# A change to a kernel

A Trainium2 kernel in raw Bass. Each change is traced through the code before it is run; then its result is given, and at the end why.

## The inputs

From the reference program:

~~~python
D_MODEL = 1024
BATCH = 1
SEQ = 512
DEPTH = 2
DEC_BATCH = 8
DEC_SEQ = 1
PAST_LEN = 4096
PAGE_SIZE = 128
MIX_WIDTH = D_MODEL
A_WIDTH = MIX_WIDTH // 2
B_WIDTH = MIX_WIDTH - A_WIDTH
HEAD_DIM = 128
A_HEADS = A_WIDTH // HEAD_DIM
B_HEADS = B_WIDTH // HEAD_DIM
CONV_W = 4
CHUNK = 64
ROPE_BASE = 10000.0
EPS = 1e-6
L2_EPS = 1e-6
FF_RAW = -(-8 * D_MODEL // 3)
D_FF = -(-FF_RAW // 256) * 256
IN_SIZES = (3 * A_WIDTH, A_WIDTH, A_HEADS, A_HEADS, B_WIDTH, B_WIDTH, B_WIDTH, B_WIDTH)
IN_WIDTH = sum(IN_SIZES)
kernel_name = "hybrid_gdn_retention_decoder_step"
_drawn_inputs = setup_inputs
def setup_inputs(seed: int = 0) -> dict:
    key = jax.random.key(seed)
    ks = jax.random.split(key, 20)
    f32 = jnp.float32
    nrm = lambda k, s, sc: jax.random.normal(k, s, f32) * sc
    return {
        "x_prompt": nrm(ks[0], (BATCH, SEQ, D_MODEL), 1.0),
        "x_sample": nrm(ks[1], (DEC_BATCH, DEC_SEQ, D_MODEL), 1.0),
        "state_conv": nrm(ks[2], (DEPTH, DEC_BATCH, CONV_W - 1, 3 * A_WIDTH), 1.0),
        "state_gdn": nrm(ks[3], (DEPTH, DEC_BATCH, A_HEADS, HEAD_DIM, HEAD_DIM), 0.5),
        "state_ret": nrm(ks[4], (DEPTH, DEC_BATCH, B_HEADS, HEAD_DIM, HEAD_DIM), 1.0),
        "w_in": nrm(ks[5], (DEPTH, D_MODEL, IN_WIDTH), D_MODEL ** -0.5),
        "conv_w": nrm(ks[6], (DEPTH, CONV_W, 3 * A_WIDTH), CONV_W ** -0.5),
        "a_log": jnp.log(jax.random.uniform(ks[7], (DEPTH, A_HEADS), f32, 1.0, 16.0)),
        "dt_bias": nrm(ks[8], (DEPTH, A_HEADS), 0.1),
        "gdn_norm_w": 1.0 + nrm(ks[9], (DEPTH, HEAD_DIM), 0.02),
        "ret_norm_w": 1.0 + nrm(ks[10], (DEPTH, HEAD_DIM), 0.02),
        "w_out": nrm(ks[11], (DEPTH, MIX_WIDTH, D_MODEL), MIX_WIDTH ** -0.5),
        "norm_mix_pre": 1.0 + nrm(ks[12], (DEPTH, D_MODEL), 0.02),
        "norm_mix_post": 1.0 + nrm(ks[13], (DEPTH, D_MODEL), 0.02),
        "norm_ffn_pre": 1.0 + nrm(ks[14], (DEPTH, D_MODEL), 0.02),
        "norm_ffn_post": 1.0 + nrm(ks[15], (DEPTH, D_MODEL), 0.02),
        "w_gate_up": nrm(ks[16], (DEPTH, D_MODEL, 2 * D_FF), D_MODEL ** -0.5),
        "w_down": nrm(ks[17], (DEPTH, D_FF, D_MODEL), D_FF ** -0.5),
    }
def setup_inputs(seed=0):
    import zlib
    import numpy as np
    out = dict(_drawn_inputs(seed))
    spreads = {}
    factors = {}
    for name, (base, spread) in spreads.items():
        noise = np.random.default_rng([zlib.crc32(name.encode()), seed]).standard_normal(out[name].shape)
        drawn = base * np.exp(spread * noise) if base else spread * noise
        out[name] = __import__('jax').numpy.asarray(drawn.astype(out[name].dtype))
    for name, factor in factors.items():
        out[name] = (out[name] * factor).astype(out[name].dtype)
    return out
~~~

## The kernel

This version passes the check below. Parts that the changes do not touch are left out, as marked.

~~~python
import math
import concourse.bass as bass
import numpy as np
from concourse import mybir
from contextlib import ExitStack
def trunk(nc, xT, w_slabs, w_ba, w_rows, dt_bias, a_log, conv_hist, state_gdn, state_ret, c_f32, c_rope,
          c_mask, yT, conv_tail, gdn_prompt, ret_prompt, gdn_sample, ret_sample, a_tmp, x_tmp):
    fp32 = mybir.dt.float32
    fp32r = mybir.dt.float32r
    bf16 = mybir.dt.bfloat16
    ALU = mybir.AluOpType
    ACT = mybir.ActivationFunctionType
    P = 128
    KT = 8
    H = 4
    NB = 8
    CW = 4
    QKV = 3 * H
    FT = 22
# ... lines 20 to 22 left out
    NC = 4
    SEQ = NC * P
    HALF = 2 * P
    NBH = NB // 2
    HC = HALF + NBH
# ... lines 28 to 33 stand in the diff
    NG = NC + NB
    NS, NW = 2, 3
# ... lines 36 to 38 left out
    C_ID, C_ONE, C_LE, C_GT = 0, P, 2 * P, 3 * P
    C_GQ = 4 * P
    C_GV = C_GQ + NC * H
    C_GQ2 = C_GV + NC * H
    C_GEND = C_GQ2 + NC * H
# ... lines 44 to 50 stand in the diff
    R_RN = R_GN + 1
    NR = R_RN + 1
    WIN = CW - 1 + SEQ
# ... lines 54 to 57 left out
    with ctx:
        def sb(name, shape, dt=fp32):
            return ctx.enter_context(nc.sbuf_tensor(name, shape, dt))
# ... lines 61 to 63 left out
        cf = sb("cf", [P, NCF])
        mask = sb("mask", [P, LEVELS, P], bf16)
# ... lines 66 to 79 left out
        beta = sb("beta", [P, NG, H])
# ... lines 81 to 85 left out
        c2 = sb("c2", [P, NC, H])
# ... lines 87 to 92 stand in the diff
        tailT = sb("tailT", [P, QKV, TAIL])
        oD = sb("oD", [P, 2 * H, NB])
        sqd = sb("sqd", [P, 2 * H, NB])
# ... lines 96 to 99 left out
        dn = sb("dn", [P, 2 * H, NB])
# ... lines 101 to 109 left out
        G_F = H * 2 * HC
        U = H * P
        HF = 2 * HC
# ... lines 113 to 117 left out
        A0 = UP0 + 4 * HF
        def at(name, where, off, shape, dt=fp32):
            return nc.alloc_sbuf_tensor_at(name, shape, dt, offset=where + 4 * off)
# ... lines 121 to 130 left out
        vT = at("vT", A0, o, [P, H, SEQ])
# ... lines 132 to 135 left out
        qT = at("qT", A0, o, [P, H, SEQ])
        o += H * SEQ
        rT = at("rT", A0, o, [P, QKV, SEQ])
# ... lines 139 to 145 stand in the diff
        gatesB = at("gatesB", A0, o, [P, H, 2, HC])
        mT0 = at("mT0", A0, o, [P, H, 2, HC])
        o += G_F
# ... lines 149 to 151 left out
        conv = at("conv", A0, o + 2 * (RAW + 1), [P, 2, CONV_N])
        gatesZ = at("gatesZ", A0, o, [P, H, 2, HC])
        assert 4 * HF <= 2 * (RAW + 1 + CONV_N) and G_F <= 2 * (RAW + 1 + CONV_N)
# ... lines 155 to 165 stand in the diff
        bv = at("bv", A0, o, [P, NC, H, P])
        o += NC * U
        S = at("S", A0, o, [P, H, P])
# ... lines 169 to 175 left out
        up = at("up", A0, 2 * FT * HF + HF, [P, 2, HC])
# ... lines 177 to 180 left out
        PS = ctx.enter_context(nc.psum_tensor("PS", [P, 8, 512], fp32))
        def bank4(i):
            return PS[:, i, :].rearrange("p (h n) -> p h n", h=H)
        def pj(slot):
            return PS[:, 2 * slot:2 * slot + 2, 0:HC]
        B_BA, B_G, B_ST, B_SD, B_DR, B_DG, B_QK, B_DN = 0, 64, 96, 128, 192, 224, 288, 352
        ident = cf[:, C_ID:C_ID + P]
        ones = cf[:, C_ONE:C_ONE + P]
        m_le = cf[:, C_LE:C_LE + P]
        m_gt = cf[:, C_GT:C_GT + P]
        ba16 = ss[0:4 * H]
        sqh = sqb[:].rearrange("p s (a n) -> p s a n", a=2)
# ... lines 193 to 199 stand in the diff
            return m.unsqueeze(1).to_broadcast([P, H, P])
        def over_cols(v, n=P):
            return v.unsqueeze(2).to_broadcast([P, v.shape[1], n])
        def halves(ap):
            return ap.rearrange("p (a n) -> p a n", a=2)
        def flat2(ap):
            return ap.rearrange("p a b -> p (a b)")
# ... lines 207 to 210 left out
        names = (
# ... lines 212 to 217 left out
            "g_ready conv_done rv_ready rs_ready bv_ready dkin_ready prod_ready mt_ready a_ready xq_ready pt_ready onR_ready "
# ... lines 219 to 228 stand in the diff
            def __init__(self, eng, own):
# ... lines 230 to 233 left out
            def go(self, ins):
                self.n += 1
                ins.then_inc(self.own, 1)
# ... lines 237 to 270 left out
        def _(sp):
# ... lines 272 to 288 left out
            sp.dma_start(mask[:], c_mask).then_inc(s["mask_loaded"], 16)
            sp.dma_start(histT[:], conv_hist).then_inc(s["hist_loaded"], 16)
            for l in range(DEPTH):
                sp.dma_start(adt[:, l, 0, :], dt_bias[l:l + 1, :].to_broadcast([P, H])).then_inc(s["adt_loaded"], 16)
                sp.dma_start(adt[:, l, 1, :], a_log[l:l + 1, :].to_broadcast([P, H])).then_inc(s["adt_loaded"], 16)
            for l in range(DEPTH):
                for n in range(SLABS):
                    if n == 25:
                        sp.wait_ge(s["a_ready"], (l + 1) * NC)
                        for d in range(NBK):
                            r = slice(d * BL, (d + 1) * BL)
                            sp.dma_start(a_tmp[l, :, d].rearrange("c r j -> r c j"), Ab[r, :, :, r].rearrange("p c h j -> p (c h) j")).then_inc(s["a_stored"], 16)
# ... lines 301 to 314 stand in the diff
                    if n == 42:
                        sp.wait_ge(s["silu_done"], (l + 1) * QKV)
                        sp.dma_start(conv_tail[l], tailT[:]).then_inc(s["tail_stored"], 16)
                    if n == 44:
                        sp.wait_ge(s["s_ready"], (l + 1) * NC)
                        sp.dma_start(gdn_prompt[l], S[:]).then_inc(s["state_stored"], 16)
                        sp.wait_ge(s["srf_ready"], l + 1)
                        sp.dma_start(ret_prompt[l], Sr[:]).then_inc(s["state_stored"], 16)
                    if l * SLABS + n >= 2:
                        slab(l * SLABS + n)
            for a, k0, k1 in Y_PARTS:
                sp.wait_ge(s["h_ready"], nth_norm(DEPTH - 1, 3) + a * KT + k1)
# ... lines 327 to 333 left out
        def _(pool):
# ... lines 335 to 339 left out
            def store_state(l, u):
                w = u // 2
                pool.wait_ge(s["dst_new"], l * 16 + u + 1)
                to = (gdn_sample if w < H else ret_sample)[l, w % H, :, 4 * (u % 2):4 * (u % 2) + 4, :]
                pool.dma_start(to, dst[:, u % 2]).then_inc(s[f"dst{u % 2}_stored"], 16)
            for l in range(DEPTH):
                def read_state(u):
                    if u < 2:
                        for a in range(2):
                            pool.wait_ge(s[f"tile_free{a}"], l * TILES // 2 + 4)
                    else:
# ... lines 351 to 390 stand in the diff
                    nc.gpsimd.tensor_tensor(S[:], S[:], over_cols(egc[:, 1, c, :]), ALU.mult).then_inc(s["s_decayed"], 1)
# ... lines 392 to 404 left out
        def _(pe):
            mm, tr = nc.tensor.matmul, nc.tensor.transpose
# ... lines 407 to 436 left out
            for l in range(DEPTH):
# ... lines 438 to 475 left out
                def proj(steps):
                    for _ in range(steps):
                        t, j = divmod(at_step[0], KT)
                        at_step[0] += 1
                        if j == 0:
                            wait_slab(l, t)
                            wait_tile(l, t)
                        ins = mm6(t % 2, (l * SLABS + t) % NW, j, Xh[:, j], Xl[:, j], j == 0, j == KT - 1)
                        if j == KT - 1:
                            ins.then_inc(s["tile_done"], 1)
# ... lines 486 to 520 left out
                def dec_read(u, i):
                    h, b = (u // 2) % H, 4 * (u % 2) + i
                    if i == 0:
                        pe.wait_ge(s[f"dst{u % 2}_loaded"], 16 * (l * 16 + u // 2 + 1))
                        if u == 0:
                            pe.wait_ge(s["eg_ready"], l + 1)
                        if u in (8, 10, 12, 14):
                            pe.wait_ge(s["silu_done"], l * QKV + 2 * H + h + 1)
                            pe.wait_ge(s["kst_ready"], l + 1)
                    if u < 8:
                        ins = mm(PS[:, 7, B_DR + h * NB + b:B_DR + h * NB + b + 1], dst[:, u % 2, i, :], rD[:, h, b:b + 1], start=True, stop=True)
                    else:
                        at_ = B_DG + (h * NB + b) * 2
                        ins = mm(PS[:, 7, at_:at_ + 2], dst[:, u % 2, i, :], qkvD[:, h:2 * H + h + 1:2 * H, b], start=True, stop=True)
                    if i == 3:
                        ins.then_inc(s["dr_mm"], 1)
# ... lines 537 to 547 stand in the diff
                        pe.wait_ge(s["silu_done"], l * QKV + H)
                        pe.wait_ge(s["rs_ready"], (l + 1) * NC)
                        pe.wait_ge(s["oR_ready"], (l + 1) * NC)
# ... lines 551 to 556 left out
                def stats(i, c):
                    if c == 0:
                        pe.wait_ge(s["sqk_ready"], l * 2 * H + i + 1)
                        if i == H:
                            pe.wait_ge(s["kst_ready"], l + 1)
                    at_ = B_ST + c * 2 * H + (i + H) % (2 * H)
                    ins = mm(PS[:, 7, at_:at_ + 1], sqb[:, i % 2, c * P:(c + 1) * P], ones[:, 0:1], start=True, stop=True)
                    if c == NC - 1:
                        ins.then_inc(s["st_mm"], 1)
# ... lines 566 to 588 left out
                def ret_out(c):
# ... lines 590 to 593 left out
                    else:
                        pe.wait_ge(s["catR_done"], l * NC + c - 1)
                    for h in range(H):
# ... lines 597 to 637 stand in the diff
                    cs = slice(c * P, (c + 1) * P)
# ... lines 639 to 695 left out
                proj(KT // 2)
# ... lines 697 to 731 stand in the diff
                    ins.then_inc(s["w_mm"], 1)
# ... lines 733 to 740 stand in the diff
                    if c == 0:
# ... lines 742 to 748 left out
                for c in range(NC):
                    cs = slice(c * P, (c + 1) * P)
                    if c:
                        pe.wait_ge(s["s_ready"], l * NC + c)
                        for h in range(H):
                            ins = mm(PS[:, 4, h * P:(h + 1) * P], wT[:, c, h, :], S[:, h, :], start=False, stop=True, skip_group_check=True)
                        ins.then_inc(s["vn_mm"], 1)
# ... lines 756 to 762 stand in the diff
                    out_tiles(c + 1, c + 2, S_OR, T_OR, H)
# ... lines 764 to 770 stand in the diff
                    if c:
# ... lines 772 to 854 left out
        def _(act):
# ... lines 856 to 867 left out
            for l in range(DEPTH):
                G0, T0 = l * SLABS, l * TILES
                def square(n, k, src, a=None, l=l):
# ... lines 871 to 891 left out
                    to = sqh[:, k % 2] if a is None else sqh[:, k % 2, a]
# ... lines 893 to 950 left out
                def silu_tile(j):
# ... lines 952 to 955 left out
                    to = (kT, vT, qT)[j // H][:, j % H, :]
# ... lines 957 to 959 left out
                    if j < H or j >= 2 * H:
                        i = j if j < H else j - H
                        act.wait_ge(s["silu_done"], l * QKV + j + 1)
                        if i >= 2:
                            act.wait_ge(s["st_mm"], l * 2 * H + i - 1)
                        A(sqb[:, i % 2, 0:SEQ], to, ACT.Square).then_inc(s["sqk_ready"], 1)
                def k_copy(c):
                    act.wait_ge(s["k_T"], l * NC + c + 1)
                    A(ktok[:, c], bank4((4, 5, 6, 4)[c]), ACT.Copy).then_inc(s["kt_ready"], 1)
                def decays(c):
                    act.wait_ge(s["dec_mm"], l * NC + c + 1)
# ... lines 971 to 976 stand in the diff
                        act.wait_ge(s["gate_pre"], l + 1)
                        if l == 0:
                            act.wait_ge(s["adt_loaded"], DEPTH * 32)
# ... lines 980 to 982 left out
                        A(gs[:], gs[:], ACT.Ln, bias=1.0).then_inc(s["gate_exp"], 1)
                    if t == 9:
                        act.wait_ge(s["gst_done"], l + 1)
                        A(adec[:], g[:, NC:NG, :], ACT.Exp)
                        A(egc[:].rearrange("p a c h -> p (a c h)"), PS[:, 7, B_G:B_G + 2 * NC * H], ACT.Exp).then_inc(s["eg_ready"], 1)
# ... lines 988 to 1017 left out
                    if t == 19:
                        decays(3)
                        silu_tables()
                        for j in range(H):
                            act.wait_ge(s[f"tile_free{j % 2}"], (T0 + 16 + j) // 2 + 1)
                            A(gatesB[:, j], gatesB[:, j], ACT.Silu).then_inc(s["gB_ready"], 1)
                    if 20 <= t < 28:
# ... lines 1025 to 1030 stand in the diff
                        sums = PS[:, 7, B_ST:B_ST + NC * 2 * H].rearrange("p (c t) -> p c t", c=NC)
                        A(lrq[:, :, 0:H], sums[:, :, 0:H], ACT.Ln, bias=L2_EPS)
                        step(A(flat2(rqd[:]), PS[:, 7, B_SD:B_SD + 2 * H * NB], ACT.Ln, bias=L2_EPS))
# ... lines 1034 to 1038 left out
                act.wait_ge(s["catR_done"], (l + 1) * NC)
                act.wait_ge(s["catDR_ready"], l + 1)
                for h in range(H):
                    A(Xh[:, H + h], gatesB[:, h], ACT.Copy).then_inc(s["catRh_ready"], 1)
                silu_tables()
# ... lines 1044 to 1051 stand in the diff
                    act.wait_ge(s["o_ready"], l * NC + c + 1)
                    for h in range(H):
# ... lines 1054 to 1059 left out
                def round_cat(c):
                    act.wait_ge(s["cat_done"], l * NC + c + 1)
                    a, cols = heads_of(c)
# ... lines 1063 to 1163 left out
        def _(dve):
# ... lines 1165 to 1173 left out
            for l in range(DEPTH):
# ... lines 1175 to 1242 left out
                def conv_tile(t, between=None):
# ... lines 1244 to 1257 left out
                    dve.wait_ge(s["tap_ready"], l * QKV + j + 1)
                    for w in range(1, CW):
# ... lines 1260 to 1262 left out
                        else:
# ... lines 1264 to 1270 stand in the diff
                        dve.wait_ge(s["dec_mm"], l * NC + c - 1)
                    else:
                        dve.wait_ge(s["rod_mm"], (l + 1) * NC)
                    V.tensor_tensor(din[c], over_heads(m_gt), over_cols(g[:, c, :]), ALU.mult).then_inc(s["dkin_ready"], 1)
                def masked(c):
# ... lines 1276 to 1279 left out
                    V.tensor_tensor(MT[:, c], bank4(6), PT[:, c], ALU.mult).then_inc(s["mt_ready"], 1)
# ... lines 1281 to 1296 stand in the diff
                    dve.wait_ge(s["tO_T"], l * NC + c + 1)
# ... lines 1298 to 1318 stand in the diff
                    if t < 2 * H:
# ... lines 1320 to 1331 left out
                    elif t < 7 * H:
# ... lines 1333 to 1354 stand in the diff
                        for a in range(2):
                            ins = V.tensor_tensor(bad[:, a * NBH:(a + 1) * NBH], ba16[:, a, HALF:HC].unsqueeze(2).to_broadcast([4 * H, NBH, 2 * H]), cf[0:4 * H, C_E8:C_E8 + 2 * H].unsqueeze(1).to_broadcast([4 * H, NBH, 2 * H]), ALU.mult)
# ... lines 1357 to 1373 left out
                    if t == 16:
                        decay_sums(0)
                        decay_sums(1)
                        dve.wait_ge(s["oRsq_ready"], (l + 1) * NC)
                        V.tensor_tensor(nrR[:, 0], nrR[:, 0], cf[:, C_GQ2:C_GQ2 + NC * H], ALU.mult).then_inc(s["nrR_pre"], 1)
                    if t == 17:
# ... lines 1380 to 1383 left out
                        dve.wait_ge(s["kst_ready"], l + 1)
# ... lines 1385 to 1390 stand in the diff
                        masked(1)
# ... lines 1392 to 1394 left out
                    if t == 19:
# ... lines 1396 to 1407 stand in the diff
                        V.tensor_tensor(sqd[:, 0:H], qkvD[:, 2 * H:3 * H], qkvD[:, 2 * H:3 * H], ALU.mult)
                        V.tensor_tensor(sqd[:, H:2 * H], qkvD[:, 0:H], qkvD[:, 0:H], ALU.mult)
                        V.tensor_tensor(dn[:, 0:H], qkvD[:, 2 * H:3 * H], qkvD[:, 0:H], ALU.mult)
                        V.tensor_tensor(dn[:, H:2 * H], rD[:, 0:H], rD[:, H:2 * H], ALU.mult).then_inc(s["prod_ready"], 1)
# ... lines 1412 to 1433 left out
                def decode_cat(gates, hs, row):
                    cols = gates[:].rearrange("p h a n -> p (h a) n")[:, :, HALF:HC]
# ... lines 1436 to 1441 left out
                    V.tensor_tensor(PT[:, c], PT[:, c], bank4(4 + c), ALU.mult).then_inc(s["pt_ready"], 1)
# ... lines 1443 to 1467 left out
                def gate_cat(c):
                    dve.wait_ge(s["oT_T"], l * NC + c + 1)
                    a, cols = heads_of(c)
                    V.scalar_tensor_tensor(gatesZ[:, :, a, cols], bank4(5), prm[:, l, R_GN:R_GN + 1], gatesZ[:, :, a, cols], ALU.mult, ALU.mult).then_inc(s["cat_done"], 1)
                def rest_cat(c):
                    dve.wait_ge(s["cath_ready"], l * NC + c + 1)
                    a, cols = heads_of(c)
# ... lines 1475 to 1558 left out
                def value_block(u):
                    if u >= 2:
                        dve.wait_ge(s["outer_mm"], l * 16 + u - 1)
                    cols = C_E3 + (u // 2 % H) * NB + (u % 2) * 4
                    n = 3 * H * NB
                    V.tensor_tensor(vblks[u % 2], vrows[:, u // 8, :].unsqueeze(1).to_broadcast([n, 4, P]), cf[0:n, cols:cols + 4].unsqueeze(2).to_broadcast([n, 4, P]), ALU.mult).then_inc(s["vblk_ready"], 1)
                def new_state(u):
# ... lines 1566 to 1568 left out
                    to = dst[:, half]
# ... lines 1570 to 1638 left out
def _constants(nc_, heads, seq, nb, past_len=4096, rope_base=10000.0):
    P = 128
    i = np.arange(P)
    gamma = 1.0 - 2.0 ** (-5.0 - np.arange(heads))
    at = np.arange(seq).reshape(nc_, P).T[:, :, None]
    grow = gamma[None, None, :] ** (at + 1.0)
    cols = [np.eye(P), np.ones((P, P)), (i[:, None] <= i[None, :]), (i[:, None] > i[None, :]),
# ... lines 1646 to 1651 stand in the diff
    tok = np.arange(seq, dtype=np.float32)
    new = np.full(nb // 2, past_len, np.float32)
# ... lines 1654 to 1656 left out
    rope = np.stack([np.concatenate([cos, cos]), np.concatenate([-sin, sin])], 1).astype(np.float32)
    rope = np.ascontiguousarray(rope.reshape(P, 2, 2, -1))
# ... lines 1659 to 1665 stand in the diff
    return w.reshape(r // 128, 128, c // 128, 128).transpose(0, 2, 1, 3)
def _slabs(w_in, w_out, w_gate_up, w_down, heads):
    H, out = heads, []
# ... lines 1669 to 1685 left out
def kernel(**inputs):
# ... lines 1687 to 1691 left out
    def add(name, a):
        arrays[name] = np.ascontiguousarray(a)
        args.append(nc.dram_tensor(name, a.shape, mybir.dt.from_np(a.dtype), kind="ExternalInput").ap())
    ins = {n: np.asarray(a) for n, a in inputs.items()}
# ... lines 1696 to 1698 left out
    P, H, kt, half = dim, heads, d // dim, seq // 2
# ... lines 1700 to 1716 left out
    c_f32, rope, mask = _constants(seq // P, H, seq, nb)
# ... lines 1718 to 1740 left out
    return tuple(np.ascontiguousarray(a) for a in (y_prompt, y_sample, conv_prompt, gdn_prompt, ret_prompt, conv_sample, gdn_sample, ret_sample))
~~~

## The check

Each version is built for the chip and then run in the instruction-level simulator with its race detector on. The run must end, and the outputs must be finite and agree with the reference within bounds. A version can fail by a data race, a semaphore race, a deadlock, NaN or inf, wrong values, a read of memory that it has not written, or a refusal by the build. The simulator fills memory that was never written with NaN and refuses most reads of bytes that still belong to an earlier tile.

## Change 1, to the kernel above

~~~diff
--- before.py
+++ after.py
@@ -28,6 +28,7 @@
     LEVELS = 3
     BL = 16
     NBK = P // BL
+    STEPS = 2 * LEVELS
     EPS = 1e-6
     L2_EPS = 1e-6
     SC = float(P) ** -0.5
@@ -44,7 +45,9 @@
     C_GS = C_GEND + H
     C_E3 = C_GS + H
     C_E8 = C_E3 + H * NB
-    NCF = C_E8 + 2 * H
+    C_MS = C_E8 + 2 * H
+    C_MF = C_MS + LEVELS
+    NCF = C_MF + LEVELS
     R_MPRE, R_MPOST, R_FPRE, R_FPOST = 0, KT, 2 * KT, 3 * KT
     R_CONV = 4 * KT
     R_GN = R_CONV + CW * QKV
@@ -87,6 +90,7 @@
         rqs = sb("rqs", [P, NC, H])
         rqs2 = sb("rqs2", [P, NC, H])
         brk = sb("brk", [P, NC, H])
+        brkm = sb("brkm", [P, LEVELS, NC, 2])
         nc1 = sb("nc1", [P, NC, H])
         qkvD = sb("qkvD", [P, QKV, NB])
         rD = sb("rD", [P, QKV, NB])
@@ -139,7 +143,6 @@
         MT = at("MT", A0, o, [P, NC, H, P])
         wT = at("wT", A0, o, [P, NC, H, P])
         PT = at("PT", A0, o + NC * U, [P, NC, H, P])
-        Xinv = at("Xinv", A0, o + 2 * NC * U, [P, NC, H, P])
         Ab = at("Ab", A0, o + 2 * NC * U, [P, NC, H, P])
         kc = at("kc", A0, o + 2 * NC * U, [P, NC, H, P])
         o += QKV * SEQ
@@ -155,11 +158,14 @@
         o += 2 * (RAW + 1 + CONV_N)
         T = at("T", A0, o, [P, 7, H, P])
         oR = at("oR", A0, o + 3 * U, [P, NC, H, P])
-        XT = at("XT", A0, o + 3 * U, [P, NC, H, P])
         Xq = at("Xq", A0, o + 2 * U, [P, BL, BL])
         Aq = at("Aq", A0, o + 2 * U + U // 2, [P, BL, BL])
         tq = at("tq", A0, o, [P, BL * BL])
         XqT = at("XqT", A0, o + U, [P, BL, BL])
+        XX_DIST = o + 3 * U - (2 * G_F + H * SEQ + 2 * NC * U)
+        XX = at("XX", A0, o + 3 * U - XX_DIST, [P, XX_DIST + NC * U])
+        Xinv = XX[:, 0:NC * U].rearrange("p (c h n) -> p c h n", c=NC, h=H)
+        XT = XX[:, XX_DIST:XX_DIST + NC * U].rearrange("p (c h n) -> p c h n", c=NC, h=H)
         o += 7 * U
         ktok = at("ktok", A0, o, [P, NC, H, P])
         o += NC * U
@@ -193,7 +199,18 @@
         din = [T[:, 0], T[:, 1], T[:, 0], T[:, 1]]
         Y = [T[:, 2], Yb[:]]
         vnew = [Xinv[:, 1], Xinv[:, 2]]
+        sec = S
+        B_V = (4, 5, 6, 4)
         vblks = [vblk0[:], vblk[:]]
+        def mixed(c, b, low, up, n):
+            pitch = XX_DIST + NC * U
+            return bass.AP(XX, c * U + low, [[pitch, P], [2 * b, n * P // (2 * b)], [XX_DIST + up - low + b, 2], [1, b]])
+        def firsts(c, b, p, n=1):
+            return mixed(c, b, (2 + p) * P, p * P, n)
+        def seconds(c, b, p, n=1):
+            return mixed(c, b, p * P, (2 + p) * P, n)
+        def in_pairs(ap, b):
+            return ap.rearrange("p (j r i) -> p j r i", r=2, i=b)
         def mT(k):
             return mT0[:, k] if k < H else mT1[:, k - H]
         def over_heads(m):
@@ -219,10 +236,10 @@
             "catR_done catDR_ready catD_ready dsq_ready dcat_ready decode_read y_ready x_new s_ready o_ready osum_ready "
             "on_ready cat_done catX_ready catRX_ready m_ready rows_ready vblk_ready dst_new act_a act_ready c1_ready "
             "k3_ready nrR_pre srf_ready gate_up "
-            "hi_split sq_ready xsq_ready rb_ready xh_ready gate_exp eg_ready rk_ready oR_ready oRsq_ready gB_ready silu_done sqk_ready tap_ready kst_ready "
+            "hi_split sq_ready xsq_ready rb_ready xh_ready gate_exp eg_ready rk_ready oR_ready oRsq_ready gB_ready silu_done second_ready sqk_ready tap_ready kst_ready "
             "kt_ready stat_exp dk_ready nrR_ready gZ_ready wT_ready vn_ready osq_ready orms_ready cath_ready "
             "catRh_ready drms_ready dcath_ready gate_silu ah_ready f_ready "
-            "x_zeroed mtk_ready kc_ready kd_ready s_decayed "
+            "cm_ready x_zeroed mtk_ready kc_ready kd_ready s_decayed "
             "dve_step act_step pool_step").split()
         s = {n: sem(n) for n in names}
         class Steps:
@@ -301,14 +318,14 @@
                     if n == 26:
                         sp.wait_ge(s["a_stored"], (l + 1) * NBK * 16)
                         sp.dma_start(Aq[:], a_tmp[l].rearrange("c d r j -> (c d) r j")).then_inc(s["a_loaded"], 16)
-                    if n == 27:
+                    if n == 30:
                         sp.wait_ge(s["xq_ready"], l + 1)
                         for i, x in enumerate((Xq, XqT)):
                             sp.dma_start(x_tmp[l, i].rearrange("c d r j -> (c d) r j"), x[:]).then_inc(s["xq_stored"], 16)
-                    if n == 28:
+                    if n == 31:
                         sp.wait_ge(s["xq_stored"], (l + 1) * 32)
-                        sp.wait_ge(s["x_zeroed"], (l + 1) * 2)
                         for i, x in enumerate((Xinv, XT)):
+                            sp.wait_ge(s["x_zeroed"], l * 2 + i + 1)
                             for d in range(NBK):
                                 r = slice(d * BL, (d + 1) * BL)
                                 sp.dma_start(x[r, :, :, r].rearrange("p c h j -> p (c h) j"), x_tmp[l, i, :, d].rearrange("c r j -> r c j")).then_inc(s["x_loaded"], 16)
@@ -351,40 +368,47 @@
                         pool.wait_ge(s["dr_mm"], l * 16 + u - 1)
                     load_state(l, u, True)
                 def masked_step(i):
-                    n = l * LEVELS * NC + i
+                    n, k, c = l * STEPS + i, i // 2, 2 * (i % 2)
                     if i < 2:
                         pool.wait_ge(s["mask_loaded"], 16)
                         pool.wait_ge(s["xq_stored"], (l + 1) * 32)
                     else:
                         pool.wait_ge(s["y_mm"], n - 1)
-                    mk = mask[:, i // NC:i // NC + 1, :].to_broadcast([P, H, P])
-                    nc.gpsimd.tensor_tensor(T[:, i % 2], MT[:, i % NC], mk, ALU.mult).then_inc(s["mtk_ready"], 1)
+                    mk = mask[:, k:k + 1, :].unsqueeze(1).to_broadcast([P, 2, 2, P])
+                    to = T[:, i % 2].rearrange("p (c a) n -> p c a n", c=2)
+                    nc.gpsimd.tensor_tensor(to, MT[:, c:c + 2, 2:4], mk, ALU.mult).then_inc(s["mtk_ready"], 1)
                 def keys_scaled(c):
-                    if c == 0:
+                    if c == 1:
                         pool.wait_ge(s["c1_ready"], l + 1)
                         pool.wait_ge(s["kt_ready"], (l + 1) * NC)
-                    pool.wait_ge(s["y_mm"], l * LEVELS * NC + 2 * NC + c + 1)
+                    pool.wait_ge(s["y_mm"], l * STEPS + STEPS - 1 + c // 2)
+                    pool.wait_ge(s["second_ready"], l * STEPS + STEPS - 1 + c // 2)
                     nc.gpsimd.tensor_tensor(kc[:, c], ktok[:, c], over_cols(nc1[:, c, :]), ALU.mult).then_inc(s["kc_ready"], 1)
-                    pool.wait_ge(s["kc_ready"], l * NC + c + 1)
+                def keys_decayed(c):
+                    if c:
+                        pool.wait_ge(s["kc_ready"], l * (NC - 1) + c)
                     nc.gpsimd.tensor_tensor(ktok[:, c], ktok[:, c], over_cols(c2[:, c, :]), ALU.mult).then_inc(s["kd_ready"], 1)
                 for u in range(10):
                     read_state(u)
+                for c in range(NC):
+                    pool.wait_ge(s["a_ready"], l * NC + c + 1)
+                    nc.gpsimd.tensor_tensor(MT[:, c, 2:4], MT[:, c, 2:4], Ab[:, c, 0:2], ALU.add).then_inc(s["cm_ready"], 1)
+                pool.wait_ge(s["cm_ready"], (l + 1) * NC)
                 pool.wait_ge(s["a_stored"], (l + 1) * NBK * 16)
                 nc.gpsimd.memset(Xinv[:].rearrange("p c h n -> p (c h n)"), 0.0).then_inc(s["x_zeroed"], 1)
                 pool.wait_ge(s["tO_T"], (l + 1) * NC)
                 nc.gpsimd.memset(XT[:].rearrange("p c h n -> p (c h n)"), 0.0).then_inc(s["x_zeroed"], 1)
-                for i in range(4):
+                masked_step(0)
+                masked_step(1)
+                for i in range(2, 5):
+                    read_state(2 * i + 6)
+                    read_state(2 * i + 7)
                     masked_step(i)
-                for i in range(4, 8):
-                    if i % 2 == 0:
-                        read_state(i + 6)
-                        read_state(i + 7)
-                    masked_step(i)
-                read_state(14)
-                read_state(15)
-                for i in range(8, 12):
-                    masked_step(i)
-                    keys_scaled(i - 8)
+                masked_step(5)
+                for c in range(1, NC):
+                    keys_scaled(c)
+                for c in range(NC):
+                    keys_decayed(c)
                 for c in range(1, NC):
                     pool.wait_ge(s["qs_mm"], l * (NC - 1) + c)
                     pool.wait_ge(s["s_ready"], l * NC + c)
@@ -537,11 +561,13 @@
                 def v_rows(c):
                     if c == 0:
                         pe.wait_ge(s["silu_done"], l * QKV + 2 * H)
-                        pe.wait_ge(s["x_new"], l * LEVELS * NC + (LEVELS - 1) * NC)
-                    else:
-                        pe.wait_ge(s["bv_ready"], l * NC + c)
-                    for h in range(H):
-                        ins = tr(PS[:, 5, h * P:(h + 1) * P], vT[:, h, c * P:(c + 1) * P], ident)
+                        pe.wait_ge(s["a_ready"], (l + 1) * NC)
+                    elif c < 3:
+                        pe.wait_ge(s["catR_done"], l * NC + c + 2)
+                    else:
+                        pe.wait_ge(s["bv_ready"], l * NC + 1)
+                    for h in range(H):
+                        ins = tr(PS[:, B_V[c], h * P:(h + 1) * P], vT[:, h, c * P:(c + 1) * P], ident)
                     ins.then_inc(s["v_T"], 1)
                 def k_rows(c):
                     if c == 0:
@@ -597,41 +623,42 @@
                         ins = tr(PS[:, 5 + c % 2, h * P:(h + 1) * P], oR[:, c, h, :], ident)
                     ins.then_inc(s["tO_T"], 1)
                 def left(i):
-                    m, c = l * LEVELS * NC + i, i % NC
+                    m, b = l * STEPS + i, BL << i // 2
                     pe.wait_ge(s["mtk_ready"], m + 1)
                     if i == 0:
                         pe.wait_ge(s["x_loaded"], (l + 1) * 2 * NBK * 16)
-                        pe.wait_ge(s["catR_done"], (l + 1) * NC)
+                        pe.wait_ge(s["bv_ready"], (l + 1) * NC)
                     else:
                         pe.wait_ge(s["y_ready"], m)
-                    if i >= NC:
-                        pe.wait_ge(s["x_new"], m - NC + 1)
-                    for h in range(H):
-                        ins = mm(PS[:, 4, h * P:(h + 1) * P], T[:, i % 2, h, :], Xinv[:, c, h, :], start=True, stop=True)
+                    if i >= 2:
+                        pe.wait_ge(s["x_new"], m - 1)
+                    for j in range(4):
+                        ins = mm(PS[:, 4, j * P:(j + 1) * P], T[:, i % 2, j, :], firsts(2 * (i % 2) + j // 2, b, j % 2), start=True, stop=True)
                     ins.then_inc(s["y_mm"], 1)
                 def right(i):
-                    m, c = l * LEVELS * NC + i, i % NC
+                    m = l * STEPS + i
                     pe.wait_ge(s["y_ready"], m + 1)
+                    pe.wait_ge(s["second_ready"], m + 1)
                     if i:
                         pe.wait_ge(s["x_new"], m)
-                    if i < (LEVELS - 1) * NC:
-                        for h in range(H):
-                            mm(PS[:, 5, h * P:(h + 1) * P], XT[:, c, h, :], Y[i % 2][:, h, :], start=True, stop=True)
-                    for h in range(H):
-                        ins = mm(PS[:, 6, h * P:(h + 1) * P], Y[i % 2][:, h, :], XT[:, c, h, :], start=True, stop=True)
+                    at_ = 0 if i // 2 < LEVELS - 1 else P // 2
+                    n = P - at_
+                    for c in range(2):
+                        for p in range(2):
+                            mm(PS[:, 5 + c, p * n:(p + 1) * n], sec[:, 2 * c + p, :], Y[i % 2][:, 2 * c + p, at_:P], start=True, stop=True)
+                        for p in range(2):
+                            ins = mm(PS[:, 5 + c, (2 + p) * n:(3 + p) * n], Y[i % 2][:, 2 * c + p, :], sec[:, 2 * c + p, at_:P], start=True, stop=True)
                     ins.then_inc(s["x_mm"], 1)
                 def step_of_inverse(i):
                     if i:
                         right(i - 1)
-                    if i < LEVELS * NC:
+                    if i < STEPS:
                         left(i)
                 def products(c):
                     if c == 0:
-                        pe.wait_ge(s["y_ready"], (l + 1) * LEVELS * NC)
+                        pe.wait_ge(s["y_ready"], (l + 1) * STEPS)
                     if c == 1:
-                        pe.wait_ge(s["bv_ready"], (l + 1) * NC)
-                    if c == 2:
-                        pe.wait_ge(s["x_new"], (l + 1) * LEVELS * NC)
+                        pe.wait_ge(s["x_new"], (l + 1) * STEPS)
                     if c == 3:
                         pe.wait_ge(s["drms_ready"], l + 1)
                         pe.wait_ge(s["decode_read"], l + 1)
@@ -697,35 +724,33 @@
                 blocks_T(2)
                 proj(KT // 2)
                 blocks_T(3)
+                proj(3 * KT + KT // 2)
                 for c in range(NC):
                     proj(KT // 2)
                     ret_out(c)
-                proj(KT)
-                proj(KT)
-                proj(KT // 2)
-                for i in range(10):
+                v_rows(0)
+                for i in range(11):
                     for b in range(KT // 2):
                         proj(1)
-                        if i in (3, 5, 7, 9):
-                            stats(H + (i - 3) // 2, b)
-                            dec_read(5 + i, b)
-                            dec_read(6 + i, b)
-                    step_of_inverse(i)
-                v_rows(0)
-                pe.wait_ge(s["prod_ready"], l + 1)
-                mm(PS[:, 7, B_SD:B_SD + 2 * H * NB], ones, flat2(sqd[:]), start=True, stop=True)
-                mm(PS[:, 7, B_QK:B_QK + 2 * H * NB], ones, flat2(dn[:]), start=True, stop=True).then_inc(s["sd_mm"], 1)
-                for i in range(10, 13):
-                    proj(KT // 2)
-                    step_of_inverse(i)
-                    v_rows(i - 9)
+                        if i in (1, 3, 5, 7):
+                            stats(H + i // 2, b)
+                            dec_read(7 + i, b)
+                            dec_read(8 + i, b)
+                    if i < 3:
+                        v_rows(i + 1)
+                    elif i < 10:
+                        step_of_inverse(i - 3)
+                    if i == 7:
+                        pe.wait_ge(s["prod_ready"], l + 1)
+                        mm(PS[:, 7, B_SD:B_SD + 2 * H * NB], ones, flat2(sqd[:]), start=True, stop=True)
+                        mm(PS[:, 7, B_QK:B_QK + 2 * H * NB], ones, flat2(dn[:]), start=True, stop=True).then_inc(s["sd_mm"], 1)
                 assert at_step[0] == 32 * KT
                 pe.wait_ge(s["dsq_ready"], l + 1)
                 mm(PS[:, 7, B_DN:B_DN + 2 * H * NB], ones, flat2(dn[:]), start=True, stop=True).then_inc(s["dsum_mm"], 1)
                 for c in range(NC):
                     products(c)
-                for c in range(NC):
-                    pe.wait_ge(s["kc_ready"], l * NC + c + 1)
+                for c in range(1, NC):
+                    pe.wait_ge(s["kc_ready"], l * (NC - 1) + c)
                     pe.wait_ge(s["pt_ready"], l * NC + c + 1)
                     for h in range(H):
                         ins = mm(PS[:, 4 + c, h * P:(h + 1) * P], kc[:, c, h, :], XT[:, c, h, :], start=True, stop=True)
@@ -733,8 +758,10 @@
                 pe.wait_ge(s["catRX_ready"], l + 1)
                 out_tiles(0, 1, S_OR, T_OR, H)
                 def u_rows(c):
-                    pe.wait_ge(s["wT_ready"], l * NC + (1 if c == 0 else NC))
-                    if c:
+                    if c == 0:
+                        pe.wait_ge(s["pt_ready"], l * NC + 1)
+                    else:
+                        pe.wait_ge(s["wT_ready"], (l + 1) * (NC - 1))
                         pe.wait_ge(s["vn_ready"], l * NC + c)
                     for h in range(H):
                         ins = mm(PS[:, 4, h * P:(h + 1) * P], XT[:, c, h, :], bv[:, c, h, :], start=h == 0, stop=c == 0, skip_group_check=True)
@@ -756,7 +783,7 @@
                         if c >= 2:
                             pe.wait_ge(s["cat_done"], l * NC + c - 1)
                         else:
-                            pe.wait_ge(s["wT_ready"], (l + 1) * NC)
+                            pe.wait_ge(s["wT_ready"], (l + 1) * (NC - 1))
                         for h in range(H):
                             ins = mm(PS[:, 5, h * P:(h + 1) * P], qT[:, h, cs], S[:, h, :], start=True, stop=True)
                         ins.then_inc(s["qs_mm"], 1)
@@ -764,7 +791,7 @@
                     pe.wait_ge(s["vn_ready"], l * NC + c + 1)
                     pe.wait_ge(s["kd_ready"], l * NC + c + 1)
                     if c == 0:
-                        pe.wait_ge(s["wT_ready"], (l + 1) * NC)
+                        pe.wait_ge(s["wT_ready"], (l + 1) * (NC - 1))
                     for h in range(H):
                         ins = mm(PS[:, 7, h * P:(h + 1) * P], ktok[:, c, h, :], vnew[c % 2][:, h, :], start=True, stop=True)
                     ins.then_inc(s["ds_mm"], 1)
@@ -971,6 +998,19 @@
                     for h in range(H):
                         ins = A(PT[:, c, h, :], PS[:, 5, h * P:(h + 1) * P], ACT.Exp, bias=lrq[:, c, H + h:H + h + 1])
                     ins.then_inc(s["dk_ready"], 1)
+                def second_blocks(i):
+                    m, b = l * STEPS + i, BL << i // 2
+                    if i == 0:
+                        act.wait_ge(s["state_stored"], l * 32)
+                        act.wait_ge(s["x_loaded"], (l + 1) * 2 * NBK * 16)
+                    else:
+                        act.wait_ge(s["x_mm"], m)
+                    if i >= 2:
+                        act.wait_ge(s["x_new"], m - 1)
+                    for c in range(2):
+                        to = in_pairs(flat2(sec[:, 2 * c:2 * c + 2, :]), b)
+                        ins = A(to, seconds(2 * (i % 2) + c, b, 0, 2), ACT.Copy)
+                    ins.then_inc(s["second_ready"], 1)
                 for t in range(32):
                     hi(G0 + t + NW)
                     if t == 6:
@@ -1025,6 +1065,9 @@
                         first_tap(t - 16)
                     if 21 <= t < 29:
                         silu_tile(t - 17)
+                    if t >= 27:
+                        for i in ((0,), (1, 2), (3, 4), (5,), ())[t - 27]:
+                            second_blocks(i)
                     if t == 29:
                         exp_tables()
                         act.wait_ge(s["sd_mm"], l + 1)
@@ -1044,8 +1087,8 @@
                 for a in range(2):
                     act.wait_ge(s[f"tile_free{a}"], (T0 + 32) // 2)
                 A(gatesZ[:], gatesZ[:], ACT.Silu).then_inc(s["gZ_ready"], 1)
-                for c in range(NC):
-                    act.wait_ge(s["w_mm"], l * NC + c + 1)
+                for c in range(1, NC):
+                    act.wait_ge(s["w_mm"], l * (NC - 1) + c)
                     A(wT[:, c], bank4(4 + c), ACT.Copy).then_inc(s["wT_ready"], 1)
                 exp_tables()
                 def row_squares(c):
@@ -1264,7 +1307,7 @@
                             ins.then_inc(s["conv_done"], 1)
                 def v_scaled(c):
                     dve.wait_ge(s["v_T"], l * NC + c + 1)
-                    V.tensor_tensor(bv[:, c], bank4(5), over_cols(beta[:, c, :]), ALU.mult).then_inc(s["bv_ready"], 1)
+                    V.tensor_tensor(bv[:, c], bank4(B_V[c]), over_cols(beta[:, c, :]), ALU.mult).then_inc(s["bv_ready"], 1)
                 def decay_sums(c):
                     dve.wait_ge(s["g_ready"], l + 1)
                     if c >= 2:
@@ -1281,16 +1324,18 @@
                 def blocks_scaled(c):
                     dve.wait_ge(s["aT_T"], l * NC + c + 1)
                     V.tensor_tensor(Ab[:, c], bank4(4), over_cols(brk[:, c, :]), ALU.mult).then_inc(s["a_ready"], 1)
-                def solve():
-                    step(V.memset(Xq[:], 0.0))
-                    step(V.memset(Xq[:].rearrange("p r j -> p (r j)")[:, 0:BL * BL:BL + 1], 1.0))
-                    dve.wait_ge(s["a_loaded"], (l + 1) * 16)
-                    for j in range(BL - 1):
+                def solve(j0, j1):
+                    if j0 == 0:
+                        step(V.memset(Xq[:], 0.0))
+                        step(V.memset(Xq[:].rearrange("p r j -> p (r j)")[:, 0:BL * BL:BL + 1], 1.0))
+                        dve.wait_ge(s["a_loaded"], (l + 1) * 16)
+                    for j in range(j0, j1):
                         below, n = slice(j + 1, BL), BL - 1 - j
                         part = tq[:, 0:n * (j + 1)].rearrange("p (r i) -> p r i", r=n)
                         step(V.tensor_tensor(part, Aq[:, below, j:j + 1].to_broadcast([P, n, j + 1]), Xq[:, j:j + 1, 0:j + 1].to_broadcast([P, n, j + 1]), ALU.mult))
                         step(V.tensor_tensor(Xq[:, below, 0:j + 1], Xq[:, below, 0:j + 1], part, ALU.subtract))
-                    V.tensor_copy(XqT[:], Xq[:].rearrange("p r j -> p j r")).then_inc(s["xq_ready"], 1)
+                    if j1 == BL - 1:
+                        V.tensor_copy(XqT[:], Xq[:].rearrange("p r j -> p j r")).then_inc(s["xq_ready"], 1)
                 def gate_ret(c):
                     if c == 0:
                         dve.wait_ge(s["gB_ready"], (l + 1) * H)
@@ -1298,21 +1343,28 @@
                     a, cols = heads_of(c)
                     V.scalar_tensor_tensor(gatesB[:, :, a, cols], bank4(5 + c % 2), prm[:, l, R_RN:R_RN + 1], gatesB[:, :, a, cols], ALU.mult, ALU.mult).then_inc(s["catR_done"], 1)
                 def inverse(i):
-                    m = l * LEVELS * NC
-                    if i < LEVELS * NC:
-                        c = i % NC
+                    m = l * STEPS
+                    if i < STEPS:
+                        c0 = 2 * (i % 2)
                         dve.wait_ge(s["y_mm"], m + i + 1)
-                        V.tensor_tensor(Y[i % 2], bank4(4), over_cols(brk[:, c, :]), ALU.mult).then_inc(s["y_ready"], 1)
+                        V.tensor_tensor(Y[i % 2], bank4(4), over_cols(flat2(brkm[:, i // 2, c0:c0 + 2, :])), ALU.mult).then_inc(s["y_ready"], 1)
                     if i:
-                        c = (i - 1) % NC
+                        c0, b = 2 * ((i - 1) % 2), BL << (i - 1) // 2
                         dve.wait_ge(s["x_mm"], m + i)
-                        if i - 1 >= NC:
-                            dve.wait_ge(s["x_new"], m + i - NC)
+                        if i > 2:
+                            dve.wait_ge(s["x_new"], m + i - 2)
                         else:
                             dve.wait_ge(s["x_loaded"], (l + 1) * 2 * NBK * 16)
-                        if i - 1 < (LEVELS - 1) * NC:
-                            V.tensor_tensor(Xinv[:, c], Xinv[:, c], bank4(5), ALU.subtract)
-                        V.tensor_tensor(XT[:, c], XT[:, c], bank4(6), ALU.subtract).then_inc(s["x_new"], 1)
+                        for c in (c0, c0 + 1):
+                            ps = PS[:, 5 + c - c0]
+                            if 2 * b < P:
+                                dve.wait_ge(s["second_ready"], m + i)
+                                low, up = firsts(c, b, 0, 2), seconds(c, b, 0, 2)
+                                V.tensor_tensor(low, low, in_pairs(ps[:, 0:2 * P], b), ALU.subtract)
+                                ins = V.tensor_tensor(up, up, in_pairs(ps[:, 2 * P:4 * P], b), ALU.subtract)
+                            else:
+                                ins = V.tensor_tensor(XT[:, c, :, b:P], XT[:, c, :, b:P], ps[:, 0:4 * b].rearrange("p (h n) -> p h n", h=H), ALU.subtract)
+                        ins.then_inc(s["x_new"], 1)
                 def ret_normed(c):
                     V.tensor_tensor(oR[:, c], oR[:, c], over_cols(nrR[:, 1, c * H:(c + 1) * H]), ALU.mult).then_inc(s["onR_ready"], 1)
                 for t in range(32):
@@ -1333,22 +1385,20 @@
                         def between():
                             if t == 20:
                                 blocks_scaled(3)
-                            if t in (21, 22):
-                                gate_ret(2 * (t - 21))
-                                gate_ret(2 * (t - 21) + 1)
-                            if t >= 25:
-                                inverse(2 * (t - 25))
+                            for c in {24: (0,), 25: (1,), 26: (3,)}.get(t, ()):
+                                gate_ret(c)
+                            for c in {26: (0,), 27: (2, 3)}.get(t, ()):
+                                v_scaled(c)
                         conv_tile(t, between)
                     else:
                         done(t)
                         if t == 7 * H:
                             dve.wait_ge(s["silu_done"], (l + 1) * QKV)
                         freed(V.tensor_tensor(gatesZ[:, t - 7 * H], pj(t % 2), rb[:], ALU.mult), t)
-                        inverse(2 * (t - 25))
-                        if t >= 30:
-                            v_scaled(2 * (t - 30) + 1)
                     if not (3 * H <= t < 4 * H or 5 * H <= t < 7 * H):
                         lo(G0 + t + NW)
+                    if 28 <= t < 31:
+                        inverse(2 * (t - 28) + 1)
                     if t == 1:
                         dve.wait_ge(s["ba_done"], l + 1)
                         step(V.tensor_tensor(ba16[:], PS[0:4 * H, 6:8, 0:HC], rb[0:4 * H], ALU.mult))
@@ -1385,6 +1435,8 @@
                         dve.wait_ge(s["eg_ready"], l + 1)
                         step(V.tensor_tensor(brk[:], beta[:, 0:NC, :], rq[:, :, H:2 * H], ALU.mult))
                         V.scalar_tensor_tensor(nc1[:], brk[:], -1.0, egc[:, 0], ALU.mult, ALU.mult).then_inc(s["c1_ready"], 1)
+                        for k in range(LEVELS):
+                            step.go(V.scalar_tensor_tensor(brkm[:, k], brk[:, :, 2:4], cf[:, C_MS + k:C_MS + k + 1], cf[:, C_MF + k:C_MF + k + 1].unsqueeze(2).to_broadcast([P, NC, 2]), ALU.mult, ALU.add))
                         masked(0)
                         decay_sums(2)
                     if t == 18:
@@ -1396,12 +1448,14 @@
                         blocks_scaled(1)
                         masked(3)
                         blocks_scaled(2)
-                    if t == 21:
-                        solve()
-                    if 25 <= t < 31:
-                        inverse(2 * (t - 24) - 1)
-                        if t >= 29:
-                            v_scaled(2 * (t - 29))
+                    if 21 <= t < 24:
+                        solve(5 * (t - 21), 5 * (t - 20))
+                    if t == 25:
+                        gate_ret(2)
+                    if t == 26:
+                        v_scaled(1)
+                    if 27 <= t < 31:
+                        inverse(2 * (t - 27))
                     if t == 28:
                         dve.wait_ge(s["silu_done"], (l + 1) * QKV)
                         step.need()
@@ -1646,6 +1700,8 @@
             grow.reshape(P, -1), (P ** -0.5 / grow).reshape(P, -1), (grow ** 2).reshape(P, -1),
             np.broadcast_to(gamma[None, :] ** seq, (P, heads)), np.broadcast_to(gamma[None, :], (P, heads)),
             np.tile(np.eye(heads * nb), (4, 1))[:P], np.tile(np.eye(2 * heads), (P, 1))[:P]]
+    second = np.stack([(i >> k) & 1 for k in range(4, 7)], 1)
+    cols += [second, 1 - second]
     c_f32 = np.concatenate([np.asarray(c, np.float64) for c in cols], 1).astype(np.float32)
     half = P // 2
     inv = np.float32(rope_base) ** (-np.arange(half, dtype=np.float32) / np.float32(half))
@@ -1659,7 +1715,7 @@
     mask = np.zeros((P, 3, P))
     for k in range(4, 7):
         j, r = i[:, None], i[None, :]
-        mask[:, k - 4, :] = (j >> (k + 1) == r >> (k + 1)) & ((r >> k) & 1 == 1) & ((j >> k) & 1 == 0)
+        mask[:, k - 4, :] = (j >> (k + 1) == r >> (k + 1)) & ((r >> k) & 1 != (j >> k) & 1)
     return c_f32, rope, mask
 def _blocks(w):
     r, c = w.shape
~~~

### Trace

1. Hunks in order.
- Constants: `STEPS = 6`, six more `cf` columns (`C_MS`, `C_MF`), and a new tile `brkm`.
- Memory: `Xinv` and `XT` become views of one tile `XX`; `sec = S` becomes scratch; `B_V = (4, 5, 6, 4)`; strided views `firsts` and `seconds` are added.
- Semaphores: `second_ready` and `cm_ready` are new. `kc_ready`, `w_mm` and `wT_ready` now count 3 per layer.
- SP: the `x_tmp` traffic moves to n = 30 and 31.
- Pool: `MT[:, c, 2:4]` gains `Ab[:, c, 0:2]`; six masked steps; keys scaled for c = 1..3.
- PE: `v_rows`, `left`, `right`, a new interleave, and the c = 0 term dropped from the w products.
- ACT: `second_blocks`. DVE: `solve` in three parts, a new `inverse`, moved `gate_ret` and `v_scaled`.
- Host: a two-sided mask and two column sets.

2. Views. `mixed` steps `[2b, ...]`, `[XX_DIST + up - low + b, 2]`, `[1, b]`. With s = 0 it gives even b-columns of `Xinv` at head offset `low`; with s = 1, odd b-columns of `XT` at `up`. The enumeration 2bg + bs + i is the natural column order. The pitch equals the row length of `XX`, and c·U + 4P never leaves a row. All later steps stay in one partition, as the Trainium skill's SBUF page requires. XX_DIST is some thousands of elements, inside a 16-bit step. That `2 * G_F + H * SEQ` is rT's offset depends on left-out lines; the printed `o += H * SEQ` and the G_F tiles fit it.

3. Is the algebra right? T holds M^T of head 2+p above the diagonal and the scaled A of head p below. `left` gives, on odd rows, M·Xinv(2+p) in even columns, and on even rows A^T·XT(p) in odd columns. `brkm` is brk on odd rows and 1 on even rows, since it computes brk·second + (1 − second); `Ab` is already scaled by row. `sec.T @ Y` then updates exactly `firsts` positions, and `Y.T @ sec` is its transpose, at `seconds` positions. The last level takes only columns 64:128 of `XT`: 4 blocks of 64 columns, matching `ps[:, 0:4 * b]`. Head order p, then 2+p, agrees. The values hold.

4. PE count. Old: 16+20+40+12 = 88. New: 28+16+44 = 88, so the assert on 32·KT holds. The start is step 168, tile 21. ret_out(0..3) fall at the end of 24, half of 25, end of 25, half of 26. v_rows(0) follows; i = 0, 1, 2 end at 26, half 27, end 27; left(0) comes at half of 28.

5. Banks. v_rows(0) uses bank 4 after all of `a_ready`. v_rows(1) uses bank 5 after `catR_done` ≥ 3, so gate_ret(2) has read it. v_rows(2) uses bank 6 after 4. v_rows(3) reuses bank 4 after `bv_ready` ≥ 1. left(0) waits `bv_ready` for all four, which also frees banks 5 and 6. Later left(i) waits `y_ready` m and right(i) waits `x_new` m. products(0) waits all `y_ready`, and products(1) all `x_new`. Each bank has its closing line.

6. Could the engines block one another? DVE: gate_ret 0, 1, 2, 3 at t = 24, 25, 25, 26; v_scaled(0), (1) at 26, (2), (3) at 27; inverse(0) at the end of 27. inverse(0) needs left(0) at half 28, whose slab and PSUM slot do not need t = 28 work. inverse(1) at t = 28 needs right(0) and left(1), after tile 28. inverse(2) needs left(2) at half 29, which waits `x_new` ≥ 1, set by inverse(1). inverse(4) needs left(4) at half 30, and inverse(6) needs right(5) at half 31. `prod_ready` follows inverse(2) at t = 28 and is needed only at i = 7.

7. ACT: second_blocks(0) at t = 27; (1), (2) at 28 need `x_mm` 1 and 2, from i = 4 and 5. (3), (4) at 29 need right(2) and right(3), at i = 6 and 7; the wait on `sd_mm` comes after, and PE issues it after step 4. (5) at 30 needs right(4), i = 8. right(5) at i = 9 needs `second_ready` 6. silu_tile(11), at t = 28, precedes second_blocks(1), so stats(7) at i = 7 is fed. No cycle.

8. Pool: masked 0 and 1, then reads 10 and 11, needed by dec_read at i = 3, which precedes left(0). Reads 12 and 13 follow masked 2 (`y_mm` ≥ 1, i = 3) and are needed at i = 5. Reads 14 and 15 follow masked 3 (`y_mm` ≥ 2, i = 4) and are needed at i = 7. masked 5 waits `y_mm` ≥ 4, from left(3) at i = 6. SP reaches n = 31 once slab 30 is issued; the wait on `x_zeroed` hangs on `tO_T`, complete at tile 26. This closes.

9. Does the Pool add disturb MT before PE transposes it? It waits `a_ready` c+1, which follows that transpose. The Xinv memset over `Ab` waits `cm_ready` and `a_stored`. Both readers are covered.

10. `sec` is S: could the old state still be going out? second_blocks(0) waits `state_stored` ≥ l·32, two stores of 16 per layer, issued after `s_ready`. Rewriting sec waits `x_mm` m, so right(i−1) has read it. For X, ACT(i) waits `x_new` m−1, the update two steps back. DVE's update of the same chunks waits `second_ready` m+i; the last-level branch lacks that line, but `x_mm` m+i comes from a right that waited on the same value.

11. kc over Xinv: c = 1 waits `y_mm` 5 and `second_ready` 5; the last readers of chunks 0 and 1 are left(4) and second_blocks(4). c = 2, 3 wait 6. DVE's final Xinv writes are steps 2 and 3, awaited by left(4) (`x_new` 3) and left(5) (4). kc_ready l·3+c fits three increments. vnew[0] lies on kc[:, 1], but u_rows(0) is issued after all w matmuls, and the Trainium skill's TensorE page says matmuls complete in program order.

12. u_rows(0) now waits `pt_ready` 1: bank 4's last reader is DVE's PT product of c = 0. wT[:, 0] is read nowhere printed, because the wT matmul stands under `if c`. Every printed wT_ready total is NC − 1.

13. `brkm` uses `step.go` with no immediate need; the solve's later `step` calls come between it and inverse(0). The Steps body is partly left out, but a wait on its running count would cover these three. T, Y and tq: masked 0 and 1 wait `xq_stored`, and Y[0] follows left(0), so the solve's scratch is free. Space grows about 120 bytes.

14. Forecast: no fault was found. The riskiest access is the in-place update through `firsts` and `seconds` beside ACT's read; it closes with `dve.wait_ge(s["second_ready"], m + i)`. The remaining risk is the unseen offset behind XX_DIST and the builder's view of the strided operands. A pass is expected.

Verdict before the run: it passes the check (chance of passing: 79 in 100).

### Result

The version passed the check. It also gave the right result on a Trainium2 chip.

## Why change 1 passed

A near version read memory that it had not written, or went out of bounds:

~~~text
RuntimeError: Attempt to read data for sbuf tensor XX_83 (id: 87) accessed memory that's potentially conflicting with
  - Xinv_66 (line 124, 
~~~

From that version to this one:

~~~diff
--- before.py
+++ after.py
@@ -144,5 +144,4 @@
         wT = at("wT", A0, o, [P, NC, H, P])
         PT = at("PT", A0, o + NC * U, [P, NC, H, P])
-        Xinv = at("Xinv", A0, o + 2 * NC * U, [P, NC, H, P])
         Ab = at("Ab", A0, o + 2 * NC * U, [P, NC, H, P])
         kc = at("kc", A0, o + 2 * NC * U, [P, NC, H, P])
@@ -160,5 +159,4 @@
         T = at("T", A0, o, [P, 7, H, P])
         oR = at("oR", A0, o + 3 * U, [P, NC, H, P])
-        XT = at("XT", A0, o + 3 * U, [P, NC, H, P])
         Xq = at("Xq", A0, o + 2 * U, [P, BL, BL])
         Aq = at("Aq", A0, o + 2 * U + U // 2, [P, BL, BL])
@@ -167,4 +165,6 @@
         XX_DIST = o + 3 * U - (2 * G_F + H * SEQ + 2 * NC * U)
         XX = at("XX", A0, o + 3 * U - XX_DIST, [P, XX_DIST + NC * U])
+        Xinv = XX[:, 0:NC * U].rearrange("p (c h n) -> p c h n", c=NC, h=H)
+        XT = XX[:, XX_DIST:XX_DIST + NC * U].rearrange("p (c h n) -> p c h n", c=NC, h=H)
         o += 7 * U
         ktok = at("ktok", A0, o, [P, NC, H, P])
@@ -1014,7 +1014,4 @@
                 for t in range(32):
                     hi(G0 + t + NW)
-                    if t >= 27:
-                        for i in ((0,), (1, 2), (3,), (5,), ())[t - 27]:
-                            second_blocks(i)
                     if t == 6:
                         act.wait_ge(s["gate_pre"], l + 1)
@@ -1069,6 +1066,8 @@
                     if 21 <= t < 29:
                         silu_tile(t - 17)
+                    if t >= 27:
+                        for i in ((0,), (1, 2), (3, 4), (5,), ())[t - 27]:
+                            second_blocks(i)
                     if t == 29:
-                        second_blocks(4)
                         exp_tables()
                         act.wait_ge(s["sd_mm"], l + 1)
~~~

The easiest place to break was the naming of the inverse's bytes. `firsts` and `seconds` build an access pattern on `XX`, while the memset, the `x_loaded` DMAs and `kc`'s product use `Xinv` and `XT`. In this version both are views: `Xinv = XX[:, 0:NC * U].rearrange(...)` and `XT = XX[:, XX_DIST:XX_DIST + NC * U].rearrange(...)`. So Pool's zeros and SP's diagonal blocks are written under the tensor that PE, ACT and DVE later read.

The near version kept `Xinv = at("Xinv", ...)` and `XT = at("XT", ...)` as tensors of their own over the same addresses. Its message says that a read of `XX_83` touched memory "potentially conflicting with" `Xinv_66`: the bytes still belonged to the other tensor. The rule comes from the check's text and the message. The reading instruction is not printed; likely it is `second_blocks(0)` or `left(0)`.

The near version also put `second_blocks(1)` and `second_blocks(2)` ahead of `silu_tile(11)` at t = 28. By the code, `second_blocks(2)` waits for right(1), which waits for `x_new` from inverse(1). DVE issues that only after `dve.wait_ge(s["silu_done"], (l + 1) * QKV)`, which needs silu_tile(11). That cycle was not run, since the read was refused first. Here `silu_tile(t - 17)` comes first.

The trace in hindsight. The forecast was right. Step 2 decided most: it takes `Xinv`, `XT` and the strided operands as parts of one tile `XX`. It never says that the sharing of a name matters, so the near version's fault was passed over rather than closed. Step 7 gives the right order of `silu_tile(11)` and `second_blocks(1)`, but credits it only with feeding stats(7); DVE's wait on `silu_done` before inverse(1) is the stricter reason. The tile counts, 28+16+44 = 88, and the 24+96 = 120 bytes recount correctly. The result settles that the builder takes the strided operands. Steps 2 and 13 rested partly on left-out lines: the offset behind `XX_DIST` and the body of `Steps`.

To carry over. When a hand-built access pattern spans two buffers that used to be separate tensors, check that the last write to those bytes before each read goes through the same tensor as the read. When ACT work with new waits joins a loop, check which DVE waits stand on the ACT instruction behind it.
